# A change to a kernel

A Trainium2 kernel in raw Bass. Each change is traced through the code before it is run; then its result is given, and at the end why.

## The inputs

From the reference program:

~~~python
D_MODEL = 1024
BATCH = 1
SEQ = 512
DEPTH = 2
CHUNK = 64
N_MIXERS = 2
POOL_WINDOWS = (2, 4, 8, 16)
N_POOL_GROUPS = len(POOL_WINDOWS)
POOL_GROUP_DIM = D_MODEL // N_POOL_GROUPS
SGU_BLOCK = 128
SGU_GROUPS = 4
SGU_DIM = D_MODEL
SGU_GROUP_DIM = SGU_DIM // SGU_GROUPS
N_MEM = 256
MEM_HEADS = 4
MEM_HEAD_DIM = D_MODEL // MEM_HEADS
D_FF = 4 * D_MODEL
EPS = 1e-6
N_A_LAYERS = (DEPTH + 1) // 2
N_B_LAYERS = DEPTH // 2
kernel_name = "hybrid_pool_sgu_memory_trunk"
_drawn_inputs = setup_inputs
def setup_inputs(seed: int = 0) -> dict:
    key = jax.random.key(seed)
    ks = jax.random.split(key, 24)
    f32 = jnp.float32
    def nrm(k, shape, scale):
        return jax.random.normal(k, shape, f32) * scale
    def gain(k, shape):
        return 1.0 + 0.05 * jax.random.normal(k, shape, f32)
    out_scale = 0.5
    return {
        "x": jax.random.normal(ks[0], (BATCH, SEQ, D_MODEL), f32),
        "mem": jax.random.normal(ks[1], (BATCH, N_MEM, D_MODEL), f32),
        "norm_mix_g": gain(ks[2], (DEPTH, D_MODEL)),
        "norm_mem_g": gain(ks[3], (DEPTH, D_MODEL)),
        "norm_memkv_g": gain(ks[4], (DEPTH, D_MODEL)),
        "norm_ffn_g": gain(ks[5], (DEPTH, D_MODEL)),
        "final_norm_g": gain(ks[6], (D_MODEL,)),
        "pool_w": nrm(ks[7], (N_A_LAYERS, N_POOL_GROUPS, POOL_GROUP_DIM, POOL_GROUP_DIM), POOL_GROUP_DIM ** -0.5),
        "pool_scale": 0.5 + 0.05 * jax.random.normal(ks[8], (N_A_LAYERS, D_MODEL), f32),
        "sgu_w_in": nrm(ks[9], (N_B_LAYERS, D_MODEL, 2 * SGU_DIM), D_MODEL ** -0.5),
        "sgu_ln_g": gain(ks[10], (N_B_LAYERS, SGU_DIM)),
        "sgu_ln_b": nrm(ks[11], (N_B_LAYERS, SGU_DIM), 0.02),
        "sgu_w_s": nrm(ks[12], (N_B_LAYERS, SGU_GROUPS, SGU_BLOCK, SGU_BLOCK), 0.5 * SGU_BLOCK ** -0.5),
        "sgu_b_s": gain(ks[13], (N_B_LAYERS, SGU_GROUPS, SGU_BLOCK)),
        "sgu_w_out": nrm(ks[14], (N_B_LAYERS, SGU_DIM, D_MODEL), out_scale * SGU_DIM ** -0.5),
        "mem_w_q": nrm(ks[15], (DEPTH, D_MODEL, D_MODEL), D_MODEL ** -0.5),
        "mem_w_kv": nrm(ks[16], (DEPTH, D_MODEL, 2 * D_MODEL), D_MODEL ** -0.5),
        "mem_w_o": nrm(ks[17], (DEPTH, D_MODEL, D_MODEL), out_scale * D_MODEL ** -0.5),
        "ffn_w1": nrm(ks[18], (DEPTH, D_MODEL, D_FF), D_MODEL ** -0.5),
        "ffn_w2": nrm(ks[19], (DEPTH, D_FF, D_MODEL), out_scale * D_FF ** -0.5),
    }
def setup_inputs(seed=0):
    import zlib
    import numpy as np
    out = dict(_drawn_inputs(seed))
    spreads = {}
    factors = {'norm_mem_g': 8.0, 'norm_memkv_g': 8.0, 'sgu_ln_g': 8.0, 'sgu_ln_b': 8.0, 'sgu_b_s': 4.402}
    for name, (base, spread) in spreads.items():
        noise = np.random.default_rng([zlib.crc32(name.encode()), seed]).standard_normal(out[name].shape)
        drawn = base * np.exp(spread * noise) if base else spread * noise
        out[name] = __import__('jax').numpy.asarray(drawn.astype(out[name].dtype))
    for name, factor in factors.items():
        out[name] = (out[name] * factor).astype(out[name].dtype)
    return out
~~~

## The kernel

This version passes the check below. Parts that the changes do not touch are left out, as marked.

~~~python
import numpy as np
import concourse.bass as bass
from concourse import mybir
F32 = mybir.dt.float32
F32R = mybir.dt.float32r
ALU = mybir.AluOpType
ACT = mybir.ActivationFunctionType
AX_X = mybir.AxisListType.X
P = 128
D = 1024
S = 512
NMEM = 256
# ... lines 13 to 16 left out
ST = S // P
NT = NMEM // P
FB = FF // D
EPS = 1e-6
# ... lines 21 to 24 left out
RING = 4
AHEAD = RING - 1
BANKS = 8
# ... lines 28 to 54 left out
STAGE = {"P1": ("sum", 0), "P5": ("sum", 1), "P6": ("sum", 2), "P4": ("sum", 3), "P3": ("22", 0), "P7": ("22", 1),
         "P2": ("21", 0)}
SUM_BUFFER = {"sum": 0, "22": 2, "21": 4}
ADDS = {"P1": ("sum", "12"), "P5": ("sum", "22"), "P3": ("22", "12"), "P6": ("sum", "21")}
REFILLS = {"P2": "21", "P7": "22", "P4": "11"}
PAIR_X, PAIR_A, PAIR_Y, PAIR_E = 0, 2, 4, 6
ROWS_PAIR = {"P1": PAIR_X, "P6": PAIR_X, "P7": PAIR_X, "P4": PAIR_X, "P2": PAIR_Y, "P5": PAIR_Y, "P3": PAIR_Y}
UPS_PAIR = {"P1": PAIR_A, "P6": PAIR_A, "P7": PAIR_A, "P4": PAIR_A, "P2": PAIR_E, "P5": PAIR_E, "P3": PAIR_E}
ROWS_PART = {"P1": (0, 0), "P2": (0, 0), "P5": (1, 1), "P3": (0, 1), "P6": (0, 1), "P7": (1, 1), "P4": (1, 0)}
# ... lines 64 to 66 left out
def rows_pair(b, p):
    if b < FB - 1:
        return ROWS_PAIR[p]
    return {PAIR_X: PAIR_E, PAIR_Y: PAIR_A if p == "P2" else PAIR_Y}[ROWS_PAIR[p]]
def ups_pair(b, p):
    return PAIR_X if b == 0 and p in ("P5", "P3") else UPS_PAIR[p]
def slot_of(b, p):
    return LAST_SLOTS[p] if b == FB - 1 else (len(ORDER) * b + ORDER.index(p)) % 3
# ... lines 75 to 81 left out
    at, base = 0, {}
# ... lines 83 to 87 left out
    at, raw, table = 0, 0, []
# ... lines 89 to 97 left out
class Numbers:
    def __init__(self):
        self.bank = {}
# ... lines 101 to 104 left out
        self.ready = {}
# ... lines 106 to 115 left out
    def add(self, key, *kinds, at=None):
        maps = {"bank": self.bank, "ready": self.ready, "hi": self.hi, "lo": self.lo, "z": self.z}
        for kind in kinds:
            if kind == "bank":
                p = self.next if at is None else at
                if at is None:
                    self.next = (p + 1) % BANKS
                self.phys[key], self.prev[key] = p, self.user.get(p, -1) + 1
                self.user[p] = self.count["bank"]
            maps[kind][key] = self.count[kind]
            self.count[kind] += 1
# ... lines 127 to 167 left out
        for part in range(2):
# ... lines 169 to 191 left out
        self.tiles("sp", 8, "bank", "ready", "z", "hi", "lo")
# ... lines 193 to 204 left out
    def attention_and_mlp(self, l):
# ... lines 206 to 208 left out
        for h in range(HEADS + 2):
# ... lines 210 to 212 left out
            if last:
                first = self.phys[f"pv{l}{h - 3}", 0] + 2
# ... lines 215 to 225 left out
                self.tiles(f"s{l}{h - 1}", 2, "bank", "ready")
# ... lines 227 to 239 left out
    def mlp_order(self, l):
        base, xs, f = self.chunk[f"f{l}"], f"xs{l}", f"f{l}"
        self.entry[l] = {at: max(self.user.get(at, -1), self.user.get(at + 1, -1)) + 1
                         for at in (PAIR_X, PAIR_A, PAIR_Y, PAIR_E)}
        self.add(f"stat_ffn{l}", "bank", at=PAIR_Y)
        for j, step in enumerate(MLP_STEPS):
            if (l,) + step == (1, "U", 0, "P3", 1):
                for n in range(4):
                    self.add(("xy", n), "ready")
            if (l,) + step == (1, "U", 0, "P6", 0):
                for n in range(4, 8):
                    self.add(("xy", n), "ready")
            if (l,) + step == (0, "D", FB - 1, "P4", 1):
                for m in range(4, 8):
# ... lines 254 to 259 stand in the diff
        for p in ("P1", "P7", "P2", "P5", "P3", "P6", "P4"):
            self.add((xs, p), "hi", "lo")
# ... lines 262 to 274 left out
def trunk_kernel(nc, x_t, x_rows, mem_t, weights, up_d, down_d, gains_d, ws_t, bs_d, lng_d, lnb_d, ident_d, band_d, last_gain_d, out):
    C = chunk_bases()
    N = Numbers()
# ... lines 278 to 280 left out
    def at(offset, name, shape, dt=F32):
        return nc.alloc_sbuf_tensor_at(name, shape, dt, offset=offset)
    def region(nbytes):
        here = place[0]
        place[0] += nbytes + (-nbytes) % 64
        return here
    KB = 1024
# ... lines 288 to 292 left out
    out_rows = at(a_off, "out_rows", [P, ST, D])
# ... lines 294 to 297 left out
    y_rows = at(b_off + tile_bytes, "y_rows", [P, ST, D])
# ... lines 299 to 301 left out
    w_hi = at(region(RING * 4 * KB), "w_hi", [P, RING, 1024], F32R)
    w_lo = at(region(RING * 4 * KB), "w_lo", [P, RING, 1024], F32R)
# ... lines 304 to 325 left out
    last_gain = at(q_off, "last_gain", [P, D])
# ... lines 327 to 334 left out
    sq = at(sq_off, "sq", [P, 2, S])
# ... lines 336 to 343 left out
          "P4": quarter_tiles(p_off, "xs_a22")}
    slots = [quarter_tiles(b_off, "slot_0"), quarter_tiles(b_off + 8 * KB, "slot_1"), quarter_tiles(p_off + 8 * KB, "slot_2")]
# ... lines 346 to 362 left out
    eps = at(region(64), "eps", [P, 1])
# ... lines 364 to 366 left out
    root_0 = at(region(64), "root_0", [P, ST])
    root_t = at(region(64), "root_t", [P, ST])
    sd_mem = at(region(64), "sd_mem", [P, NT])
    first_root = at(region(64), "first_root", [P, 1])
# ... lines 371 to 375 left out
    r_sum = at(region(64), "r_sum", [P, ST])
    bn = at(region(ST * 2 * 6 * 4), "bn", [P, ST, 2, 6])
# ... lines 378 to 385 stand in the diff
    r2 = at(region(64), "r2", [P, ST])
    negative_r2 = at(region(64), "negative_r2", [P, ST])
    assert place[0] <= nc.sbuf_usable_end, (place[0], nc.sbuf_usable_end)
    psum = nc.alloc_psum_tensor("psum", [P, BANKS, S], F32)
    def sem(name):
        return nc.alloc_semaphore(name)
    w_loaded = [sem(f"w_loaded{i}") for i in range(RING)]
# ... lines 393 to 402 left out
    out_stored = sem("out_stored")
    whi_ready = sem("whi_ready")
    wlo_ready = sem("wlo_ready")
    psum_ready = sem("psum_ready")
# ... lines 407 to 420 left out
    root_step = sem("root_step")
# ... lines 422 to 431 left out
    sdln_ready = sem("sdln_ready")
    norm_ready = sem("norm_ready")
# ... lines 434 to 443 stand in the diff
    last_added = [sem(f"last_added{i}") for i in range(2)]
    up_loaded = [sem(f"up_loaded{i}") for i in range(6)]
# ... lines 446 to 459 left out
    rows_read = sem("rows_read")
    staged_ready = sem("staged_ready")
    rows_added = [sem(f"rows_added{i}") for i in range(len(STAGED))]
    tile_ready = sem("tile_ready")
# ... lines 464 to 469 stand in the diff
    def row_gain(c):
        for name, first, l in (("k0", 0, 0), ("v0", 0, 0), ("v0b", 4, 0), ("k1", 0, 1), ("v1", 0, 1)):
            n = dict(PARTS)[name]
            if C[name] <= c < C[name] + n:
                return gain(f"kv{l}", c - C[name] + first)
        return 1.0
    def bank(key):
        return psum[:, N.phys[key], :]
    def pair(at):
        return psum[:, at:at + 2, :]
    def wide(tile):
        return tile[:].rearrange("p (b m) n -> p b (m n)", b=2)
    def step(l, kind, b, p, h):
        return C[f"f{l}"] + STEP_AT[kind, b, p, h]
# ... lines 484 to 490 left out
    def buffer(kind, b, i):
# ... lines 492 to 495 left out
        return up_22[:, i - 2, :] if i // 2 == 1 else w_raw[:, (first_raw(0) + (i if i < 2 else i - 2)) % RING, :]
# ... lines 497 to 504 left out
    def s_count(l, b, i):
        return 4 * (FB * l + b) + i
# ... lines 507 to 512 stand in the diff
        return y_rows[:, 2 * i:2 * i + 2, COLS[j]]
    assert first_raw(0) % RING == first_raw(1) % RING
    with nc.Block() as block:
        @block.sync
        def _(sp):
            def load(c, slot):
                sp.dma_start(w_raw[:, slot, :], weights[c]).then_inc(w_loaded[slot], 16)
            def quarter(l, kind, b, name, half):
                i = SUM_BUFFER["sum" if name == "11" else name] + half
                source, loaded = (up_d, up_loaded) if kind == "U" else (down_d, quarter_loaded)
                sp.dma_start(buffer(kind, b, i), source[FB * l + b, 2 * QUARTERS.index(name) + half]).then_inc(loaded[i], 16)
            def refill(l, kind, b, p):
                for half in range(2):
                    sp.wait_ge(wlo_ready, step(l, kind, b, p, half) + 1)
                    quarter(l, kind, b + 1, REFILLS[p], half)
            def mem_piece(i):
                k = slice(*MEM_PIECES[i])
                sp.dma_start(mem0_raw[:, k, :], mem_t[:, k, :]).then_inc(mem_loaded[i], 16)
            def x_half(half):
                k = slice(KT // 2 * half, KT // 2 * (half + 1))
                sp.dma_start(x[:, k, :], x_t[:, k, :]).then_inc(x_loaded[half], 16)
            def rows_half(half):
                t = slice(ST // 2 * half, ST // 2 * (half + 1))
                sp.dma_start(x_tok[:, t, :], x_rows[:, t, :]).then_inc(rows_loaded[half], 16)
            def next_load(r):
                sp.wait_ge(wlo_ready, N.split[r - RING] + 1)
# ... lines 539 to 564 left out
            def mlp_loads(l):
# ... lines 566 to 592 left out
                for half in range(2):
                    sp.wait_ge(wlo_ready, step(l, "U", FB - 1, "P7", half) + 1)
# ... lines 595 to 599 left out
            sp.wait_ge(psum_ready, N.ready["f0", "U", FB - 1, "P7", 1] + 1)
            for half in range(2):
                sp.wait_ge(x_stored[half], 16)
            sp.dma_start(x_back[:], x_saved).then_inc(x_back_loaded, 16)
            r = first_raw(0)
            for i, p in enumerate(("P4", "P2")):
                for half in range(2):
                    sp.wait_ge(wlo_ready, step(0, "U", FB - 1, p, half) + 1)
                    load(r + 2 * i + half, (r + 2 * i + half) % RING)
            for r in range(first_raw(0) + RING, first_raw(1)):
# ... lines 610 to 620 stand in the diff
            def hi_weights(c):
                if c >= CHUNKS:
                    return
                slot, r = c % RING, N.raw[c]
                if c >= RING:
                    act.wait_ge(psum_ready, N.used[c - RING] + 1)
                act.wait_ge(w_loaded[r % RING], 16 * (r // RING + 1))
                act.activation(w_hi[:, slot, :], w_raw[:, r % RING, :], ACT.Copy, scale=row_gain(c)).then_inc(whi_ready, 1)
            def hi_quarter(c):
                l, kind, b, p, half = mlp_step(c)
                part, added = STAGE[p]
                i = SUM_BUFFER[part] + half
                loaded, adds = (up_loaded, up_added) if kind == "U" else (quarter_loaded, quarter_added)
                act.wait_ge(psum_ready, N.used[c - RING] + 1)
# ... lines 635 to 644 left out
                act.activation(w_hi[:, c % RING, :], buffer(kind, b, i), ACT.Copy).then_inc(whi_ready, 1)
# ... lines 646 to 677 left out
            def row_squares(t):
# ... lines 679 to 681 left out
                squares = (z, sq)[t % 2]
                act.activation(squares[:].rearrange("p a s -> p (a s)"), x_tok[:, t, :], ACT.Square,
                               accum_out=ssq_tok[:, t:t + 1]).then_inc(rowstat_ready, 1)
# ... lines 685 to 787 left out
            def mlp(l):
                def ahead(kind, b, p, half):
                    hi_ahead(l, kind, b, p, half)
# ... lines 791 to 807 left out
                        act.activation(tile[:], tile[:], ACT.Relu, scale=1.0 if ready == "P2" else -1.0).then_inc(relu_ready, 1)
# ... lines 809 to 951 left out
                if l:
                    act.dma_start(last_gain[:], last_gain_d.partition_broadcast(P)).then_inc(gain_loaded, 16)
# ... lines 954 to 958 left out
                operand(b, "P7", a21, summed=4)
                ahead("D", b, "P6", 0)
# ... lines 961 to 966 stand in the diff
            def last_rows():
# ... lines 968 to 979 stand in the diff
                act.wait_ge(rows_read, read_count(1, b, "P6"))
                for t in range(2):
                    squares(t, 1)
                act.wait_ge(rows_read, read_count(1, b, "P2"))
# ... lines 984 to 1008 stand in the diff
                hi_residual_tile(("xt", m), "mix1", m)
                act.activation(row_sq[:, m, :], x[:, m, :], ACT.Square).then_inc(squares_ready, 1)
# ... lines 1011 to 1021 left out
            for i in range(8):
# ... lines 1023 to 1029 left out
                if i % 4 == 3:
                    for t in range(ST):
# ... lines 1032 to 1034 left out
                        act.activation(v_raw[:, t, i // 4 * 512:i // 4 * 512 + 512], bank(("sv", r)), ACT.Gelu_apprx_tanh,
                                       scale=r_tok[:, t:t + 1]).then_inc(gelu_ready, 1)
# ... lines 1037 to 1077 left out
        def _(dve):
# ... lines 1079 to 1110 left out
            root_steps = [0]
            def reciprocal_root(out_ap, sd_ap, value, nt, ready):
                def step(ins):
                    root_steps[0] += 1
                    ins.then_inc(root_step, 1)
                    dve.wait_ge(root_step, root_steps[0])
                r0, t = root_0[:, 0:nt], root_t[:, 0:nt]
                step(dve.reciprocal(r0, sd_ap))
                step(dve.tensor_tensor(t, r0, r0, ALU.mult))
                step(dve.tensor_tensor(t, t, value, ALU.mult))
                step(dve.tensor_scalar(t, t, -0.5, 1.5, ALU.mult, ALU.add))
                dve.tensor_tensor(out_ap, r0, t, ALU.mult).then_inc(ready, 1)
# ... lines 1123 to 1229 left out
            for n in range(8):
                cols = slice(n % 2 * 512, n % 2 * 512 + 512)
# ... lines 1232 to 1254 left out
            def attention(l, stat):
# ... lines 1256 to 1267 left out
                def softmax(h):
# ... lines 1269 to 1278 left out
                    dve.reciprocal(r_sum[:], row_sum[:]).then_inc(rsum_ready, 1)
                    dve.wait_ge(rsum_ready, n + 1)
                    for t in range(ST):
                        ins = dve.tensor_scalar(probs[:, t, :], probs[:, t, :], r_sum[:, t:t + 1], None, ALU.mult)
                        if t % 2:
                            ins.then_inc(taken, 1)
# ... lines 1285 to 1300 left out
                for m in range(8):
                    add_residual(f"o{l}", m)
                    lo_any(C[f"o{l}"] + m + AHEAD)
                    if m == 3:
                        lo(N.hi[f"xs{l}", "P1"], xs["P1"][1][:], xg[:, 0:4, TOK[0]], xs["P1"][0][:]).then_inc(lo_ready, 1)
# ... lines 1306 to 1315 stand in the diff
                def x_part(p, src):
                    lo(N.hi[f"xs{l}", p], xs[p][1][:], src, xs[p][0][:]).then_inc(lo_ready, 1)
# ... lines 1318 to 1341 left out
                def operand(b, p, src):
                    hi_part, lo_part = slots[slot_of(b, p)]
                    lo(N.hi[f"f{l}", b, p], lo_part[:], src[:], hi_part[:]).then_inc(lo_ready, 1)
# ... lines 1345 to 1355 left out
                def last_sum_s4(b):
                    part_done(b, "P2")
                    dve.wait_ge(s_step, s_count(l, b, 2))
                    dve.scalar_tensor_tensor(out=a12[:], in0=a12[:], scalar=-1.0, in1=last_s2[:], op0=ALU.mult,
# ... lines 1360 to 1363 left out
                def sum_s2(b):
                    part_done(b, "P1")
                    dve.wait_ge(s_step, s_count(l, b, 2))
                    dve.scalar_tensor_tensor(out=a11[:], in0=s1[:], scalar=-1.0, in1=a11[:], op0=ALU.mult,
                                             op1=ALU.subtract).then_inc(s_step, 1)
                def sum_s4(b):
                    part_done(b, "P2")
# ... lines 1371 to 1377 stand in the diff
                        dve.wait_ge(rows_added[0], 16 * (l + 1))
                    elif before in READS[b][:READS[b].index(p)]:
                        dve.wait_ge(rows_read, read_count(l, b, before))
                    elif b:
                        dve.wait_ge(rows_read, read_count(l, b - 1, before))
# ... lines 1383 to 1389 stand in the diff
                            dve.wait_ge(psum_ready, N.ready[f"f{l}", "D", b, p, 1] + 1)
                        y = y_rows[:, 2 * i + t, COLS[j]]
                        if l == b == 0 and p in ("P1", "P5", "P3", "P4"):
                            dve.tensor_scalar(y, psum[:, rows_pair(b, p) + t, :], scale[:, 2 * i + t:2 * i + t + 1], None,
                                              ALU.mult).then_inc(rows_read, 1)
                            continue
                        dve.scalar_tensor_tensor(out=y, in0=psum[:, rows_pair(b, p) + t, :], scalar=scale[:, 2 * i + t:2 * i + t + 1],
                                                 in1=y, op0=ALU.mult, op1=ALU.add).then_inc(rows_read, 1)
                def row_scales():
                    key = f"stat_ffn{l}"
                    dve.wait_ge(sums_ready, stat)
                    dve.tensor_scalar(mean_sq[:], bank(key)[:, 0:ST], 1.0 / D, EPS, ALU.mult, ALU.add).then_inc(taken, 1)
                    dve.wait_ge(taken, N.bank[key] + 1)
                    dve.reciprocal(r2[:], mean_sq[:]).then_inc(r2_step, 1)
                    dve.wait_ge(r2_step, 2 * l + 1)
                    dve.tensor_scalar(negative_r2[:], r2[:], -1.0, None, ALU.mult).then_inc(r2_step, 1)
# ... lines 1406 to 1414 left out
                dve.scalar_tensor_tensor(out=xg[:, 0:4, TOK[0]], in0=xg[:, 0:4, TOK[1]], scalar=-1.0, in1=xg[:, 0:4, TOK[0]],
                                         op0=ALU.mult, op1=ALU.subtract).then_inc(xs_step, 1)
# ... lines 1417 to 1527 left out
                read(b - 1, "P4")
# ... lines 1529 to 1535 left out
                read(b, "P3")
                operand(b, "P7", a21)
                ahead("D", b, "P6", 0)
                ahead("D", b, "P6", 1)
                read(b, "P6")
# ... lines 1541 to 1552 stand in the diff
                    tile_added(4)
                    tile_added(5)
                    for m in (4, 5):
# ... lines 1556 to 1560 left out
                    read(b, "P4")
                    for m in (6, 7):
                        lo_residual("xg_sgu", "mix1", m)
# ... lines 1564 to 1600 stand in the diff
                lo_weights(C["sv"] + i + AHEAD)
                if i == 0:
                    for m in range(4):
# ... lines 1604 to 1680 left out
        def _(pool):
# ... lines 1682 to 1701 left out
            def add_quarters(l, kind, b, p):
                part, name = ADDS[p]
# ... lines 1704 to 1711 left out
            def add_staged(l, i):
                b, p = STAGED[i]
                part = ROWS_PART[p]
                pool.wait_ge(rows_read, read_count(l, FB - 2, "P7"))
                pool.wait_ge(staged_ready, 2 * l + 2)
                pool.dma_start(y_part(*part), staged[i][:], accum_op=ALU.add).then_inc(rows_added[i], 16)
# ... lines 1718 to 1741 left out
                    pool.tensor_tensor(ssq[:], ssq[:], row_sq[:, m, :], ALU.add).then_inc(ssq_step, 1)
            sum_squares(3)
            sum_squares(4, 0, KT - 1)
# ... lines 1745 to 1750 stand in the diff
                pe.matmul(out_ap, s_hi, m_lo, start=start, stop=False)
                pe.matmul(out_ap, s_hi, m_hi, start=False, stop=False)
                return pe.matmul(out_ap, s_lo, m_hi, start=False, stop=stop)
# ... lines 1754 to 1761 left out
            def ring(c):
                s = c % RING
                return w_hi[:, s, :].rearrange("p (k n) -> p k n", k=KT), w_lo[:, s, :].rearrange("p (k n) -> p k n", k=KT)
# ... lines 1765 to 1774 left out
            def gate_rows(half):
                for quarter in range(4):
# ... lines 1777 to 1780 left out
                    for t in range(ST):
# ... lines 1782 to 1784 left out
                        for j in range(2):
# ... lines 1786 to 1788 left out
                            tok = slice(t * P, (t + 1) * P)
# ... lines 1790 to 1813 left out
            def kv_chunk(c, name, k, m_hi, m_lo):
# ... lines 1815 to 1818 left out
                for r in (0, 2, 1, 3) if c == 0 else range(2 * NT):
# ... lines 1820 to 1824 left out
                    tok, cols = slice(r // 2 * P, r // 2 * P + P), slice(r % 2 * 512, r % 2 * 512 + 512)
# ... lines 1826 to 1870 left out
            for part in range(2):
                kv_chunk(C["v0b"] + part, "v0", 4 + part, mem0_hi, mem0_lo)
                for t in range(ST):
                    for m in range(4 * part, 4 * part + 4):
# ... lines 1875 to 1883 left out
                        to = bank(key)[:, t * P:t * P + n]
                        pe.matmul(to, y_lo[:, t, dims], band_hi[:, g, min(t, 1), 0:n], start=(t == 0), stop=False,
                                  skip_group_check=True)
                        last = pe.matmul(to, y_hi[:, t, dims], band_hi[:, g, min(t, 1), 0:n], start=False, stop=(t == ST - 1),
                                         skip_group_check=True)
                        if t == 0:
                            pe.matmul(bank(key)[:, 0:PAD], y_hi[:, 0, dims], edge_lo[:, g, :], start=False, stop=False,
                                      skip_group_check=True)
# ... lines 1892 to 1895 left out
            def attention(l, stat, norm):
# ... lines 1897 to 1901 left out
                def scores(h):
                    wait_split((f"q{l}", 2 * h + 1))
                    for t in range(ST):
# ... lines 1905 to 1907 left out
                        tok = slice(t * P, (t + 1) * P)
# ... lines 1909 to 1923 left out
                def values(h):
                    for j in range(2):
                        key = (f"pv{l}{h}", j)
                        wait_bank(key)
                        cols = slice((2 * h + j) * P, (2 * h + j + 1) * P)
# ... lines 1929 to 1970 left out
            def mlp(l, stat, norm):
                def up(b, p, half):
                    c = step(l, "U", b, p, half)
                    pe.wait_ge(wlo_ready, c + 1)
                    h, lw = (w[:, c % RING, :].rearrange("p (k n) -> p k n", k=4) for w in (w_hi, w_lo))
                    x_hi, x_lo = xs[p]
                    fresh = p in ("P1", "P2", "P5")
                    for m in range(2):
                        to = psum[:, ups_pair(b, p) + half, m * NMEM:(m + 1) * NMEM]
                        tile = slice(m * P, (m + 1) * P)
                        for k in range(4):
                            pe.matmul(to, h[:, k, tile], x_lo[:, k, :], start=fresh and m == k == 0, stop=False, skip_group_check=True)
# ... lines 1983 to 1988 stand in the diff
                    wait_split((f"f{l}", b, p))
                    s_hi, s_lo = slots[slot_of(b, p)]
                    for t in tiles:
                        if tile_waits is not None:
                            pe.wait_ge(waited, tile_waits[t])
                        tok = slice(t * P, (t + 1) * P)
                        for j in range(2):
                            k = 2 * kp + j
                            cols = COLS[j]
                            first = fresh and kp == j == 0
                            to = psum[:, rows_pair(b, p) + t, :]
                            pe.matmul(to, s_hi[:, k, tok], w_lo[:, c % RING, cols], start=first, stop=False, skip_group_check=True)
                            pe.matmul(to, s_hi[:, k, tok], w_hi[:, c % RING, cols], start=False, stop=False, skip_group_check=True)
                            last = pe.matmul(to, s_lo[:, k, tok], w_hi[:, c % RING, cols], start=False,
                                             stop=(kp == 1 and j == 1), skip_group_check=True)
                        if (b, t, kp) == (FB - 1, 0, 1) and p in ("P5", "P7"):
                            last.then_inc(tile_ready, 1)
                    return last
# ... lines 2007 to 2013 left out
                def read_done(b, p):
                    pe.wait_ge(rows_read, read_count(l, b, p))
# ... lines 2016 to 2021 left out
                def rows_from_tiles(first):
                    for n in range(first, first + 4):
                        if first:
                            pe.wait_ge(rows_taken, n - 3)
                        to = psum[:, (4, 5, 6, 7)[n % 4], :]
# ... lines 2027 to 2122 left out
                down(b, "P2", 0, fresh=True).then_inc(psum_ready, 1)
                read_done(b - 1, "P3")
                down_product(b, "P5", fresh=True)
                waits = [2 * l + t + 1 for t in range(2)]
                down(b, "P3", 0, tile_waits=waits, waited=staged_ready).then_inc(psum_ready, 1)
                down(b, "P3", 1).then_inc(psum_ready, 1)
                read_done(b, "P1")
                down_product(b, "P6")
                down(b, "P2", 1).then_inc(psum_ready, 1)
                read_done(b, "P6")
                down_product(b, "P7")
                waits = [read_count(l, b, "P7", t) for t in range(2)]
                if l == 0:
                    down(b, "P4", 0, tile_waits=waits).then_inc(psum_ready, 1)
                    read_done(b, "P7")
# ... lines 2138 to 2146 stand in the diff
                    for t in range(ST):
                        last = pe.transpose(bank(("xt", m))[:, t * P:(t + 1) * P], y_rows[:, t, m * P:(m + 1) * P], ident[:])
# ... lines 2149 to 2151 left out
            for quarter in gate_rows(0):
                if quarter == 0:
                    pe.wait_ge(rows_read, read_count(0, FB - 1, "P4"))
# ... lines 2155 to 2164 left out
            for m in range(8):
                wait_bank(("sp", m))
                cols = slice(m * P, (m + 1) * P)
# ... lines 2168 to 2238 left out
    out = nc.dram_tensor("out_rows", (ST, P, D), F32, kind="ExternalOutput").ap()
# ... lines 2240 to 2242 left out
~~~

## The check

Each version is built for the chip and then run in the instruction-level simulator with its race detector on. The run must end, and the outputs must be finite and agree with the reference within bounds. A version can fail by a data race, a semaphore race, a deadlock, NaN or inf, wrong values, a read of memory that it has not written, or a refusal by the build. The simulator fills memory that was never written with NaN and refuses most reads of bytes that still belong to an earlier tile.

## Change 1, to the kernel above

~~~diff
--- before.py
+++ after.py
@@ -254,6 +254,7 @@
                     self.add(("xt", m), "ready")
             if (l,) + step == (1, "D", FB - 1, "P4", 0):
                 self.add(("last", 0), "ready")
+                self.add(("last", 1), "ready")
                 continue
             self.add((f,) + step, "ready")
             self.used[base + j] = self.count["ready"] - 1
@@ -378,8 +379,9 @@
     mv = at(region(64), "mv", [P, ST, 2])
     sd_ln = at(region(64), "sd_ln", [P, ST])
     r_ln = at(region(64), "r_ln", [P, ST])
-    half_ssq = at(region(64), "half_ssq", [P, 2, ST])
-    last_bias = at(region(64), "last_bias", [P, ST])
+    half_ssq = at(region(64), "half_ssq", [P, 3, ST])
+    last_bias = at(region(64), "last_bias", [P, 2, ST])
+    last_sum = at(region(64), "last_sum", [P, ST])
     last_ms = at(region(64), "last_ms", [P, ST])
     last_sd = at(region(64), "last_sd", [P, ST])
     last_r = at(region(64), "last_r", [P, ST])
@@ -434,10 +436,9 @@
     affine_step = sem("affine_step")
     gated_ready = sem("gated_ready")
     masked = sem("masked")
-    out_ready = [sem(f"out_ready{i}") for i in range(4)]
+    out_ready = [sem(f"out_ready{i}") for i in range(3)]
     gain_loaded = sem("gain_loaded")
     lastsq_ready = sem("lastsq_ready")
-    scaled_ready = sem("scaled_ready")
     lastbias_ready = sem("lastbias_ready")
     quarter_loaded = [sem(f"quarter_loaded{i}") for i in range(6)]
     quarter_added = [sem(f"quarter_added{i}") for i in range(4)]
@@ -464,6 +465,11 @@
     lasty_ready = sem("lasty_ready")
     lastsd_ready = sem("lastsd_ready")
     lastr_ready = sem("lastr_ready")
+    rowsum_ready = sem("rowsum_ready")
+    first_roots = sem("first_roots")
+    rows_step = sem("rows_step")
+    first_r = sem("first_r")
+    scaled_half = sem("scaled_half")
     def gain(name, m):
         i = GAINS.index(name) * 8 + m
         return gains[:, i:i + 1]
@@ -507,6 +513,8 @@
     def read_count(l, b, p, t=1):
         before = sum(2 * len(READS[a]) for a in range(b)) + l * sum(2 * len(order) for order in READS.values())
         return before + 2 * READS[b].index(p) + t + 1
+    LAST_BANK = PAIR_X
+    QUARTER_COLS = (slice(0, 256), slice(256, 512))
     TOK = (slice(0, NMEM), slice(NMEM, S))
     COLS = (slice(0, 512), slice(512, 1024))
     def y_part(i, j):
@@ -610,11 +618,14 @@
                 next_load(r)
             mlp_loads(1)
             for t in range(2):
-                sp.wait_ge(out_ready[(3, 0)[t]], 1)
-                sp.dma_start(out[1 - t], out_rows[:, 1 - t, :]).then_inc(out_stored, 16)
-            for t in range(2, ST):
-                sp.wait_ge(out_ready[1], t - 1)
-                sp.dma_start(out[t, :, COLS[0]], out_rows[:, t, COLS[0]]).then_inc(out_stored, 16)
+                sp.wait_ge(out_ready[0], t + 1)
+                sp.dma_start(out[t], out_rows[:, t, :]).then_inc(out_stored, 16)
+            sp.wait_ge(out_ready[1], 1)
+            sp.dma_start(out[2, :, COLS[0]], out_rows[:, 2, COLS[0]]).then_inc(out_stored, 16)
+            sp.wait_ge(out_ready[2], 1)
+            sp.dma_start(out[2, :, COLS[1]], out_rows[:, 2, COLS[1]]).then_inc(out_stored, 16)
+            sp.wait_ge(out_ready[1], 2)
+            sp.dma_start(out[3, :, COLS[0]], out_rows[:, 3, COLS[0]]).then_inc(out_stored, 16)
             sp.wait_ge(out_stored, 16 * (2 + 2 * 2))
         @block.scalar
         def _(act):
@@ -961,6 +972,8 @@
                 ahead("D", b, "P6", 1)
                 operand(b, "P4", a22, h=2)
                 ahead("D", b, "P2", 1)
+                if l:
+                    act.activation(first_root[:], eps[:], ACT.Sqrt)
                 ahead("D", b, "P7", 0)
                 if l == 0:
                     ahead("D", b, "P7", 1)
@@ -968,12 +981,15 @@
                 def squares(t, half):
                     act.activation(sq[:, t % 2, :], y_rows[:, t, COLS[half]], ACT.Square,
                                    accum_out=half_ssq[:, half, t:t + 1]).then_inc(lastsq_ready, 1)
+                def quarter_squares(i):
+                    act.activation(sq[:, 1, QUARTER_COLS[i]], y_rows[:, 3, QUARTER_COLS[i]], ACT.Square,
+                                   accum_out=half_ssq[:, (2, 0)[i], 3:4]).then_inc(lastsq_ready, 1)
                 def row_root(t):
-                    act.wait_ge(lastsq_ready, (3, 4, 7, 8)[t])
-                    act.activation(last_sd[:, t:t + 1], half_ssq[:, 0, t:t + 1], ACT.Sqrt, bias=last_bias[:, t:t + 1],
-                                   scale=1.0 / D).then_inc(lastsd_ready, 1)
+                    act.wait_ge(lastsq_ready, (7, 9)[t - 2])
+                    act.wait_ge(lastbias_ready, t - 1)
+                    act.activation(last_sd[:, t:t + 1], half_ssq[:, 0, t:t + 1], ACT.Sqrt, bias=last_bias[:, 0, t:t + 1],
+                                   scale=4.0 / D).then_inc(lastsd_ready, 1)
                 def scaled_out(t, cols, ready):
-                    act.wait_ge(lastr_ready, max(t, 1))
                     act.activation(out_rows[:, t, cols], out_rows[:, t, cols], ACT.Copy,
                                    scale=last_r[:, t:t + 1]).then_inc(ready, 1)
                 b = FB - 1
@@ -984,25 +1000,35 @@
                 for t in range(2):
                     act.wait_ge(lastsq_ready, t + 1)
                     squares(t, 0)
-                act.wait_ge(rows_read, read_count(1, b, "P7"))
-                for t in range(2, ST):
-                    act.wait_ge(lastsq_ready, t + 1)
-                    squares(t, 1)
-                act.wait_ge(lastbias_ready, 1)
-                for t in range(2):
-                    row_root(t)
+                act.wait_ge(rowsum_ready, 1)
+                act.activation(last_sd[:, 0:2], last_sum[:, 0:2], ACT.Sqrt, bias=eps[:], scale=1.0 / D).then_inc(lastsd_ready, 1)
+                act.wait_ge(rows_read, read_count(1, b, "P7", 0))
+                act.wait_ge(lastsq_ready, 3)
+                squares(2, 1)
+                act.wait_ge(first_r, 1)
+                act.wait_ge(scaled_half, 2)
+                scaled_out(0, slice(0, 1024), out_ready[0])
+                act.wait_ge(rows_read, read_count(1, b, "P7", 1))
+                act.wait_ge(lastsq_ready, 4)
+                squares(3, 1)
+                act.wait_ge(scaled_half, 3)
+                scaled_out(1, slice(0, 1024), out_ready[0])
                 act.wait_ge(lasty_ready, 1)
+                act.wait_ge(lastsq_ready, 5)
                 squares(2, 0)
                 row_root(2)
-                act.wait_ge(scaled_ready, 3)
-                scaled_out(0, slice(0, 1024), out_ready[0])
                 act.wait_ge(lasty_ready, 2)
-                squares(3, 0)
+                act.wait_ge(lastsq_ready, 6)
+                quarter_squares(0)
+                act.wait_ge(lasty_ready, 3)
+                quarter_squares(1)
                 row_root(3)
+                act.wait_ge(scaled_half, 5)
                 for t in range(2, ST):
+                    act.wait_ge(lastr_ready, t - 1)
                     scaled_out(t, COLS[1], out_ready[2])
-                    act.wait_ge(out_ready[2], t - 1)
-                    act.dma_start(out[t, :, COLS[1]], out_rows[:, t, COLS[1]]).then_inc(out_stored, 16)
+                act.wait_ge(out_ready[2], 2)
+                act.dma_start(out[3, :, COLS[1]], out_rows[:, 3, COLS[1]]).then_inc(out_stored, 16)
             attention(0, 2)
             mlp(0)
             def gate_input(m):
@@ -1306,10 +1332,11 @@
                         dve.tensor_tensor(xs_s3[:], xg[:, 0:4, TOK[0]], xg[:, 0:4, TOK[1]], ALU.subtract).then_inc(xs_step, 1)
                         dve.wait_ge(xs_step, 4 * l + 1)
                         lo(N.hi[f"xs{l}", "P7"], xs["P7"][1][:], xs_s3[:], xs["P7"][0][:]).then_inc(lo_ready, 1)
-            def gained(i, j, after):
-                dve.wait_ge(rows_read, read_count(1, FB - 1, after))
-                dve.tensor_tensor(out_rows[:, 2 * i:2 * i + 2, COLS[j]], y_part(i, j),
-                                  last_gain[:, None, COLS[j]].broadcast_to([P, 2, 512]), ALU.mult).then_inc(scaled_ready, 1)
+            def gained(rows, j, after, t):
+                dve.wait_ge(rows_read, read_count(1, FB - 1, after, t))
+                n = rows.stop - rows.start
+                dve.tensor_tensor(out_rows[:, rows, COLS[j]], y_rows[:, rows, COLS[j]],
+                                  last_gain[:, None, COLS[j]].broadcast_to([P, n, 512]), ALU.mult).then_inc(scaled_half, 1)
             def mlp(l, stat, norm):
                 def ahead(kind, b, p, half):
                     lo_ahead(l, kind, b, p, half)
@@ -1371,7 +1398,7 @@
                     dve.wait_ge(s_step, s_count(l, b, 3))
                     dve.scalar_tensor_tensor(out=a12[:], in0=a12[:], scalar=-1.0, in1=a11[:], op0=ALU.mult,
                                              op1=ALU.subtract).then_inc(s_step, 1)
-                def read(b, p, tile_waits=False):
+                def read(b, p, tile_waits=False, tiles=(0, 1)):
                     i, j = ROWS_PART[p]
                     before = PART_BEFORE[p]
                     if (b, p) == (FB - 1, "P7"):
@@ -1383,7 +1410,7 @@
                     elif l:
                         dve.wait_ge(rows_taken, 8)
                     scale = r2 if p in ("P1", "P2", "P4") else negative_r2
-                    for t in range(2):
+                    for t in tiles:
                         if tile_waits and t == 0:
                             dve.wait_ge(tile_ready, 2 * l + ("P5", "P7").index(p) + 1)
                         else:
@@ -1541,12 +1568,18 @@
                 operand(b, "P4", a22)
                 ahead("D", b, "P2", 1)
                 read(b, "P2")
-                ahead("D", b, "P7", 0)
                 if l:
                     dve.wait_ge(gain_loaded, 16)
-                    gained(0, 1, "P6")
-                read(b, "P7", tile_waits=True)
+                    gained(slice(0, 2), 1, "P6", 1)
+                    gained(slice(0, 1), 0, "P2", 0)
+                    read(b, "P7", tile_waits=True, tiles=(0,))
+                    dve.wait_ge(lastsd_ready, 1)
+                    dve.reciprocal(root_0[:, 0:2], last_sd[:, 0:2]).then_inc(first_roots, 1)
+                    ahead("D", b, "P7", 0)
+                    read(b, "P7", tiles=(1,))
                 if l == 0:
+                    ahead("D", b, "P7", 0)
+                    read(b, "P7", tile_waits=True)
                     ahead("D", b, "P7", 1)
                     part_done(b, "P7")
                     dve.wait_ge(x_back_loaded, 16)
@@ -1564,37 +1597,41 @@
                     lo_weights(C["sv"] + 2)
             def last_rows():
                 b = FB - 1
-                def row_scale(first, n):
-                    rows = slice(first, first + n)
-                    for t in range(first, first + n):
-                        dve.wait_ge(lastsq_ready, (3, 4, 7, 8)[t])
-                        dve.tensor_scalar(last_ms[:, t:t + 1], half_ssq[:, 0, t:t + 1], 1.0 / D, last_bias[:, t:t + 1],
-                                          ALU.mult, ALU.add)
-                    dve.wait_ge(lastsd_ready, first + n)
-                    reciprocal_root(last_r[:, rows], last_sd[:, rows], last_ms[:, rows], n, lastr_ready)
-                def last_sum(t, ready):
-                    dve.wait_ge(psum_ready, ready + 1)
-                    dve.scalar_tensor_tensor(out=y_rows[:, t, COLS[0]], in0=psum[:, PAIR_E + t - 2, :], scalar=r2[:, t:t + 1],
-                                             in1=y_rows[:, t, COLS[0]], op0=ALU.mult, op1=ALU.add).then_inc(lasty_ready, 1)
-                def first_columns(t, n):
-                    dve.wait_ge(lastr_ready, n)
+                def row_scale(t):
+                    def step(ins):
+                        root_steps[0] += 1
+                        ins.then_inc(root_step, 1)
+                        dve.wait_ge(root_step, root_steps[0])
+                    one = slice(t, t + 1)
+                    dve.wait_ge(lastsq_ready, (7, 9)[t - 2])
+                    dve.wait_ge(lastbias_ready, t - 1)
+                    dve.tensor_scalar(last_ms[:, one], half_ssq[:, 0, one], -4.0 / D, last_bias[:, 1, one], ALU.mult, ALU.add)
+                    dve.wait_ge(lastsd_ready, t)
+                    step(dve.reciprocal(root_0[:, one], last_sd[:, one]))
+                    step(dve.scalar_tensor_tensor(out=root_t[:, one], in0=root_0[:, one], scalar=last_ms[:, one],
+                                                  in1=root_0[:, one], op0=ALU.mult, op1=ALU.mult))
+                    dve.scalar_tensor_tensor(out=last_r[:, one], in0=root_t[:, one], scalar=3.0, in1=root_0[:, one],
+                                             op0=ALU.add, op1=ALU.mult).then_inc(lastr_ready, 1)
+                def last_sum_of(t, cols, key, src):
+                    dve.wait_ge(psum_ready, N.ready[key] + 1)
+                    dve.scalar_tensor_tensor(out=y_rows[:, t, cols], in0=src, scalar=r2[:, t:t + 1],
+                                             in1=y_rows[:, t, cols], op0=ALU.mult, op1=ALU.add).then_inc(lasty_ready, 1)
+                def first_columns(t):
+                    dve.wait_ge(lastr_ready, t - 1)
+                    dve.wait_ge(lasty_ready, (1, 3)[t - 2])
                     dve.scalar_tensor_tensor(out=out_rows[:, t, COLS[0]], in0=y_rows[:, t, COLS[0]], scalar=last_r[:, t:t + 1],
                                              in1=last_gain[:, COLS[0]], op0=ALU.mult, op1=ALU.mult).then_inc(out_ready[1], 1)
-                gained(1, 1, "P7")
-                dve.wait_ge(lastsq_ready, 6)
-                dve.tensor_scalar(last_bias[:], half_ssq[:, 1, :], 1.0 / D, EPS, ALU.mult, ALU.add).then_inc(lastbias_ready, 1)
-                dve.wait_ge(lastbias_ready, 1)
-                gained(0, 0, "P2")
-                last_sum(2, N.ready["last", 0])
-                row_scale(0, 2)
-                dve.wait_ge(lastr_ready, 1)
-                dve.wait_ge(scaled_ready, 3)
-                dve.tensor_scalar(out_rows[:, 1, :], out_rows[:, 1, :], last_r[:, 1:2], None, ALU.mult).then_inc(out_ready[3], 1)
-                last_sum(3, N.ready["f1", "D", b, "P4", 1])
-                row_scale(2, 1)
-                first_columns(2, 2)
-                row_scale(3, 1)
-                first_columns(3, 3)
+                gained(slice(1, 2), 0, "P2", 1)
+                gained(slice(2, 3), 1, "P7", 0)
+                last_sum_of(2, COLS[0], ("last", 0), psum[:, PAIR_E, :])
+                gained(slice(3, 4), 1, "P7", 1)
+                last_sum_of(3, COLS[0], ("last", 1), psum[:, PAIR_E + 1, :])
+                row_scale(2)
+                dve.wait_ge(lasty_ready, 2)
+                last_sum_of(3, QUARTER_COLS[1], ("f1", "D", b, "P4", 1), psum[:, LAST_BANK, QUARTER_COLS[0]])
+                first_columns(2)
+                row_scale(3)
+                first_columns(3)
             attention(0, 2)
             mlp(0, 3, 1)
             for i in range(8):
@@ -1745,6 +1782,32 @@
             add_quarters(1, "U", 0, "P1")
             sum_squares(4, KT - 1)
             mlp(1)
+            def row_bias(t):
+                one = slice(t, t + 1)
+                src = half_ssq[:, 1, one]
+                if t == 3:
+                    pool.wait_ge(lastsq_ready, 8)
+                    pool.tensor_tensor(last_sum[:, one], half_ssq[:, 1, one], half_ssq[:, 2, one], ALU.add).then_inc(rows_step, 1)
+                    pool.wait_ge(rows_step, 4)
+                    src = last_sum[:, one]
+                pool.tensor_scalar(last_bias[:, 1, one], src, -4.0 / D, -4.0 * EPS, ALU.mult, ALU.add)
+                pool.tensor_scalar(last_bias[:, 0, one], src, 4.0 / D, 4.0 * EPS, ALU.mult, ALU.add).then_inc(lastbias_ready, 1)
+            two, t = root_0[:, 0:2], root_t[:, 0:2]
+            pool.wait_ge(lastsq_ready, 4)
+            pool.tensor_tensor(last_sum[:, 0:2], half_ssq[:, 0, 0:2], half_ssq[:, 1, 0:2], ALU.add).then_inc(rowsum_ready, 1)
+            pool.wait_ge(rowsum_ready, 1)
+            pool.tensor_scalar(last_ms[:, 0:2], last_sum[:, 0:2], 1.0 / D, EPS, ALU.mult, ALU.add)
+            pool.wait_ge(first_roots, 1)
+            pool.tensor_tensor(t, two, two, ALU.mult).then_inc(rows_step, 1)
+            pool.wait_ge(rows_step, 1)
+            pool.tensor_tensor(t, t, last_ms[:, 0:2], ALU.mult).then_inc(rows_step, 1)
+            pool.wait_ge(rows_step, 2)
+            pool.tensor_scalar(t, t, -0.5, 1.5, ALU.mult, ALU.add).then_inc(rows_step, 1)
+            pool.wait_ge(rows_step, 3)
+            pool.tensor_tensor(last_r[:, 0:2], two, t, ALU.mult).then_inc(first_r, 1)
+            pool.wait_ge(lastsq_ready, 5)
+            row_bias(2)
+            row_bias(3)
         @block.tensor
         def _(pe):
             def three(out_ap, s_hi, s_lo, m_hi, m_lo, start, stop):
@@ -1983,6 +2046,20 @@
                             pe.matmul(to, h[:, k, tile], x_hi[:, k, :], start=False, stop=False, skip_group_check=True)
                             last = pe.matmul(to, lw[:, k, tile], x_hi[:, k, :], start=False, stop=(k == 3), skip_group_check=True)
                     last.then_inc(psum_ready, 1)
+                def last_columns(part):
+                    b, t = FB - 1, 1
+                    s_hi, s_lo = slots[slot_of(b, "P4")]
+                    tok = slice(t * P, (t + 1) * P)
+                    to = psum[:, (rows_pair(b, "P4") + t, LAST_BANK)[part], QUARTER_COLS[0]]
+                    for k in range(4):
+                        c = step(l, "D", b, "P4", k // 2)
+                        cols = slice(k % 2 * 512 + part * 256, k % 2 * 512 + part * 256 + 256)
+                        pe.matmul(to, s_hi[:, k, tok], w_lo[:, c % RING, cols], start=(part == 1 and k == 0), stop=False,
+                                  skip_group_check=True)
+                        pe.matmul(to, s_hi[:, k, tok], w_hi[:, c % RING, cols], start=False, stop=False, skip_group_check=True)
+                        last = pe.matmul(to, s_lo[:, k, tok], w_hi[:, c % RING, cols], start=False, stop=(k == 3),
+                                         skip_group_check=True)
+                    last.then_inc(psum_ready, 1)
                 def down(b, p, kp, fresh=False, tiles=(0, 1), tile_waits=None, waited=rows_read):
                     c = step(l, "D", b, p, kp)
                     pe.wait_ge(wlo_ready, c + 1)
@@ -2138,9 +2215,11 @@
                     tiles_from_rows(4)
                     down(b, "P4", 1).then_inc(psum_ready, 1)
                 else:
-                    for t in range(2):
-                        down(b, "P4", 0, tiles=(t,), tile_waits=waits)
-                        down(b, "P4", 1, tiles=(t,)).then_inc(psum_ready, 1)
+                    down(b, "P4", 0, tiles=(0,), tile_waits=waits)
+                    down(b, "P4", 1, tiles=(0,)).then_inc(psum_ready, 1)
+                    pe.wait_ge(rows_read, waits[1])
+                    for part in range(2):
+                        last_columns(part)
             def tiles_from_rows(first):
                 for m in range(first, first + 4):
                     wait_bank(("xt", m))
~~~

### Trace

1. Hunks in order.
   - `mlp_order` adds `("last", 1)`.
   - `half_ssq` becomes [P,3,ST], `last_bias` [P,2,ST], and `last_sum` is new.
   - `out_ready` has 3 members, `scaled_ready` goes, and five semaphores arrive.
   - `LAST_BANK` = bank 0, plus `QUARTER_COLS`.
   - SP: six stores reordered.
   - ACT: a dummy Sqrt and a rewritten `last_rows`.
   - DVE: `gained`, `read(tiles=)`, the moved `ahead("D", b, "P7", 0)`, a rewritten `last_rows`.
   - Pool: a Newton step for rows 0 and 1, and `row_bias`.
   - PE: `last_columns`.

2. `psum_ready` numbering. In layer 1, step P4,0 now adds `("last",0)` and `("last",1)`, then P4,1 adds its own key: three counts. PE increments at `down(b, "P4", 1, tiles=(0,))`, at `last_columns(0)` and at `last_columns(1)`: three, in that order. `down(b, "P4", 0, tiles=(0,))` increments nothing, matching the `continue`. The numbers agree.

3. Arithmetic of the split tile. In `FB-1`, `rows_pair` maps P4 to PAIR_E, so t=1 is bank 7. P4 is never `fresh`: it accumulates on what P7 left there.
   - Part 0 adds weight columns 0:256 (k even) or 512:768 (k odd) into bank 7 columns 0:256.
   - Part 1 writes 256:512 or 768:1024 into bank 0 columns 0:256 with `start=True` at k=0.
   Does part 1 lose the earlier accumulation in bank 7 columns 256:512? DVE's `last_sum_of(3, COLS[0], ("last", 1), psum[:, PAIR_E + 1, :])` adds all 512 columns, so that old sum enters y there. The later quarter call then adds bank 0 to y columns 256:512. Both use `r2`. The total is the same sum as before.

4. Is bank 0 free? In the last block rows use PAIR_E, PAIR_A and PAIR_Y, and ups use PAIR_A and PAIR_E (the PAIR_X case needs b == 0). The last PAIR_X rows are those of block FB-2, read by `read(b - 1, "P4")`. PE waits `pe.wait_ge(rows_read, waits[1])`, the later P7 tile 1 count, and DVE runs in order. The Trainium skill says a `first_mm` clears bits only in its own bank and quadrants, so bank 7 keeps accumulating.

5. PSUM collisions. DVE reads bank 7 after `("last",1)` while PE writes bank 0. DVE reads bank 6 after `("last",0)` while PE may write bank 7. PE writes bank 7 only after `rows_read >= waits[1]`. Bank 0 is read only after its own key. No pair meets in one bank. Weight chunks P4,0 and P4,1 were waited on by the preceding `down` calls on the same queue, and so was the operand split.

6. The moved `ahead`. PE's order is P2 1, P7 0, P7 1, P4 0, P4 1, so with AHEAD 3 `ahead("D", b, "P7", 0)` prepares P4 1. DVE now does this after tile 0 of P7 and after `lastsd_ready >= 1`. Could that be a cycle? P7's own chunks were prepared by the P6 calls. `lastsd_ready` needs ACT's first four squares (rows_read for P6 and P2, already given) and Pool's `rowsum_ready`, which needs lastsq 4. None of these needs P4 1. ACT's hi part for P4 1 waits for the ring slot's last use, P2 1, which comes earlier. Pool's preceding mlp lines are partly omitted; the visible staged add waits only on earlier reads. No cycle in what is printed. Layer 0 keeps its old order.

7. `read` split. The first call takes tile 0 with `tile_ready >= 4`. The second takes tile 1 and falls to the `else` wait on P7's `psum_ready`. It still makes two `rows_read` increments in order t=0, t=1, so `waits` stay valid.

8. `lastsq_ready` run by hand: squares (0,1)=1, (1,1)=2, (0,0)=3, (1,0)=4, (2,1)=5, (3,1)=6, (2,0)=7, quarter 0 = 8, quarter 1 = 9. Scratch `sq` reuse: (2,1) waits 3, (3,1) waits 4, (2,0) waits 5, quarter 0 waits 6; quarter 1 uses the other 256 columns of the same row and follows that wait. `(7, 9)[t - 2]`, Pool's 4, 5 and 8, all match. Slots: row 3 uses half_ssq [1,3], [2,3], [0,3], each written once.

9. `scaled_half`: rows 0:2 cols 1 =1, row 0 cols 0 =2, row 1 cols 0 =3, row 2 cols 1 =4, row 3 cols 1 =5. ACT waits 2, 3 and 5 before the matching `scaled_out`. `lasty_ready`: row 2 =1, row 3 full =2, row 3 quarter =3. The quarter add follows `dve.wait_ge(lasty_ready, 2)`. Quarter 0 on ACT reads y 0:256 while DVE may write 256:512: disjoint bytes.

10. Newton values. For t=2: sd = sqrt(4v) = 2√v, `last_ms` = -4v, r0 = 1/(2√v), and (−4v·r0² + 3)·r0 = 2·r0 = 1/√v. Correct. For t=3 the bias comes from `last_sum`, half 1 plus quarter 0, and half_ssq[0,3] supplies quarter 1. Rows 0 and 1 use the plain form. `lastsd_ready` reaches 1, 2, 3; `row_scale(t)` waits t. `lastbias_ready` reaches 1, 2, waited as t−1. `rows_step` reaches 3, then 4 in `row_bias(3)`.

11. Pool orderings. `last_ms[:, 0:2]` carries no increment; it is read after `rows_step >= 1`, raised by a later Pool instruction. `last_bias[:, 1]` likewise is published by the next instruction's `lastbias_ready`. Is that sufficient? The Trainium skill describes each Q7 core as strict FIFO over its own partitions, with an instruction complete only once all eight have drained. All these operands are on the same partitions, so the later completion covers the earlier write. In the new code Pool and DVE share `root_t` in separate columns: 0:2 against 2 and 3; in `root_0` DVE also writes 0:2, with the reciprocal that raises `first_roots`. Pool reads 0:2 after `first_roots`.

12. Early `gained(slice(0, 1), 0, "P2", 0)` writes bytes 0 to 2 KiB at `a_off`, sooner than before. The previous version wrote 2 to 4 KiB at the same point. Other aliases at `a_off` are among the omitted lines, so a hit on a 2 KiB neighbour cannot be excluded, though the printed quarter tiles are larger. `last_gain` is awaited by `gain_loaded`.

13. Outputs. `out_ready[0]` counts 1, 2 for rows 0, 1. `out_ready[1]` and `[2]` each reach 2. Stores: rows 0 and 1 whole, two halves for each of rows 2 and 3, six times 16 = 96, as the final wait asks. Each store waits for the scaled columns it sends. `first_columns(3)` waits lastr 2 and lasty 3. The dummy Sqrt writes `first_root`, for which no printed reader remains.

14. Space grows by 64 bytes: 48 and 32 byte tensors fit their 64-byte regions. Net three semaphores are added. Neither total can be formed. Matmul slices end at column 1024. DVE operands all start at partition 0, and Pool touches only SBUF.

15. Weighing up. No printed line produces a fault. The riskiest new access is PE's write of bank 0, closed by `pe.wait_ge(rows_read, waits[1])`. What remains open is the `a_off` aliasing and the Pool writes published by a later instruction. The forecast is that the version should pass.

Verdict before the run: it passes the check (chance of passing: 82 in 100).

### Result

The version passed the check. It also gave the right result on a Trainium2 chip.

## Why change 1 passed

A near version failed with a data race:

~~~text
PsumBankConflict: PSUM bank conflict (core 0): DVE READ(psum) and the earlier PE WRITE(psum) both use PSUM bank 7, partitions 0-31, and nothing orders them: the earlier instruction is PE instruction #6519 and engine DVE is only synchronized with PE instructions through #6507.
Prior Instruction I-12393 :  PE Matmult out=[dt.float32@psum_set+3840:[[4096, 128], [1, 256]]] in=[dt.float32r@w_hi_63_set+1792:[[4096, 128], [1, 256]], dt.float32r@slot_0_lo_117_set+896:[[1024, 128], [1, 128]]] start_tensor_calc=False stop_tensor_calc=True tile_size=(128, 128) tile_position=(0, 0)  update:S[psum_ready]++1
[cut]
~~~

From that version to this one:

~~~diff
--- before.py
+++ after.py
@@ -514,4 +514,5 @@
         before = sum(2 * len(READS[a]) for a in range(b)) + l * sum(2 * len(order) for order in READS.values())
         return before + 2 * READS[b].index(p) + t + 1
+    LAST_BANK = PAIR_X
     QUARTER_COLS = (slice(0, 256), slice(256, 512))
     TOK = (slice(0, NMEM), slice(NMEM, S))
@@ -1612,7 +1613,7 @@
                     dve.scalar_tensor_tensor(out=last_r[:, one], in0=root_t[:, one], scalar=3.0, in1=root_0[:, one],
                                              op0=ALU.add, op1=ALU.mult).then_inc(lastr_ready, 1)
-                def last_sum_of(t, cols, key):
+                def last_sum_of(t, cols, key, src):
                     dve.wait_ge(psum_ready, N.ready[key] + 1)
-                    dve.scalar_tensor_tensor(out=y_rows[:, t, cols], in0=psum[:, PAIR_E + t - 2, cols], scalar=r2[:, t:t + 1],
+                    dve.scalar_tensor_tensor(out=y_rows[:, t, cols], in0=src, scalar=r2[:, t:t + 1],
                                              in1=y_rows[:, t, cols], op0=ALU.mult, op1=ALU.add).then_inc(lasty_ready, 1)
                 def first_columns(t):
@@ -1623,9 +1624,10 @@
                 gained(slice(1, 2), 0, "P2", 1)
                 gained(slice(2, 3), 1, "P7", 0)
-                last_sum_of(2, COLS[0], ("last", 0))
+                last_sum_of(2, COLS[0], ("last", 0), psum[:, PAIR_E, :])
                 gained(slice(3, 4), 1, "P7", 1)
-                last_sum_of(3, QUARTER_COLS[0], ("last", 1))
+                last_sum_of(3, COLS[0], ("last", 1), psum[:, PAIR_E + 1, :])
                 row_scale(2)
-                last_sum_of(3, QUARTER_COLS[1], ("f1", "D", b, "P4", 1))
+                dve.wait_ge(lasty_ready, 2)
+                last_sum_of(3, QUARTER_COLS[1], ("f1", "D", b, "P4", 1), psum[:, LAST_BANK, QUARTER_COLS[0]])
                 first_columns(2)
                 row_scale(3)
@@ -2049,9 +2051,10 @@
                     s_hi, s_lo = slots[slot_of(b, "P4")]
                     tok = slice(t * P, (t + 1) * P)
-                    to = psum[:, rows_pair(b, "P4") + t, QUARTER_COLS[part]]
+                    to = psum[:, (rows_pair(b, "P4") + t, LAST_BANK)[part], QUARTER_COLS[0]]
                     for k in range(4):
                         c = step(l, "D", b, "P4", k // 2)
                         cols = slice(k % 2 * 512 + part * 256, k % 2 * 512 + part * 256 + 256)
-                        pe.matmul(to, s_hi[:, k, tok], w_lo[:, c % RING, cols], start=False, stop=False, skip_group_check=True)
+                        pe.matmul(to, s_hi[:, k, tok], w_lo[:, c % RING, cols], start=(part == 1 and k == 0), stop=False,
+                                  skip_group_check=True)
                         pe.matmul(to, s_hi[:, k, tok], w_hi[:, c % RING, cols], start=False, stop=False, skip_group_check=True)
                         last = pe.matmul(to, s_lo[:, k, tok], w_hi[:, c % RING, cols], start=False, stop=(k == 3),
~~~

The place most likely to break is the split of the last output tile. DVE reads the first part of that tile while PE is still computing the second part.

The passing version sends part 1 to another bank: `to = psum[:, (rows_pair(b, "P4") + t, LAST_BANK)[part], QUARTER_COLS[0]]`. Part 0 goes to bank 7 and part 1 to bank 0, so the DVE read after `("last", 1)` shares no bank with part 1. `start=(part == 1 and k == 0)` makes bank 0 begin fresh. DVE adds all of bank 7 first, then bank 0.

The near version kept both parts in bank 7. Its message names a write at `psum_set+3840`, which is 7·512 + 256, so it is part 1's columns 256:512. DVE was synchronized through #6507, and #6519 is 12 matmuls later, exactly part 1's 4·3. The DVE read is therefore likely `last_sum_of(3, QUARTER_COLS[0], ("last", 1))`.

The rule is the message's: same bank and partitions, unordered, though the columns differ. The Trainium skill's PSUM page agrees, with collisions per bank and quadrant at any address. The near version on a chip is not run.

The trace in hindsight. Steps 3 to 5 decided it: separate banks, the sum completed by two adds, and bank 0 free after `waits[1]`.

Step 1 is false in "SP: six stores reordered": SP issues five of the six stores, and ACT issues the sixth, `out[3, :, COLS[1]]`. Step 6 is false in "the visible staged add waits only on earlier reads": `add_staged` also has `pool.wait_ge(staged_ready, 2 * l + 2)`, whose increments are not printed. Step 12 is false in "wrote 2 to 4 KiB": the old `gained(0, 1, "P6")` covered two rows, so it wrote 2 to 4 and 6 to 8 KiB.

Step 12's doubt about neighbours at `a_off` rested on left-out lines. Step 6's freedom from a cycle did so in part. The pass settles both for this simulator run, as it does step 11's Pool writes published by a later instruction. The chip run gave the right result.

To carry over. When an accumulating matmul tile is split by columns so that another engine can read one part early, check that the part still being written lies in a different PSUM bank. Then check that the new bank starts fresh and that the old partial sum is added exactly once.
